# A change to a kernel

A Trainium2 kernel in Tile. Each change is traced through the code before it is run; then its result is given, and at the end why.

## The inputs

From the reference program:

~~~python
D_MODEL = 1024
BATCH = 1
SEQ = 1024
DEPTH = 1
PLE_DIM = 256
HEAD_DIM = 64
DIFF_HEADS = 4
DIFF_QK = 2 * HEAD_DIM
DIFF_V = 2 * HEAD_DIM
DIFF_WIDTH = DIFF_HEADS * DIFF_V
DIL_HEADS = 8
DIL_WIDTH = DIL_HEADS * HEAD_DIM
DIL_PATTERNS = ((128, 1), (512, 4), (2048, 16))
MIX_WIDTH = DIFF_WIDTH + DIL_WIDTH
Q_BLOCK = 128
NORM_EPS = 1e-6
MASK_VALUE = -1e30
IN_SPLIT_SIZES = (
    DIFF_HEADS * DIFF_QK,
    DIFF_HEADS * DIFF_QK,
    DIFF_WIDTH,
    DIL_WIDTH,
    DIL_WIDTH,
    DIL_WIDTH,
    MIX_WIDTH,
)
IN_WIDTH = sum(IN_SPLIT_SIZES)
IN_SPLIT_IDX = tuple(int(v) for v in np.cumsum(IN_SPLIT_SIZES)[:-1])
kernel_name = "hymba_diff_dilated_alibi_ple_encoder"
_drawn_inputs = setup_inputs
def setup_inputs(seed: int = 0) -> dict:
    key = jax.random.key(seed)
    ks = jax.random.split(key, 20)
    f32 = jnp.float32
    def gain(k, n):
        return 1.0 + 0.02 * jax.random.normal(k, (DEPTH, n), f32)
    return {
        "x": jax.random.normal(ks[0], (BATCH, SEQ, D_MODEL), f32),
        "p": jax.random.normal(ks[1], (DEPTH, BATCH, SEQ, PLE_DIM), f32),
        "mix_norm_g": gain(ks[2], D_MODEL),
        "w_in": jax.random.normal(ks[3], (DEPTH, D_MODEL, IN_WIDTH), f32) * D_MODEL ** -0.5,
        "diff_q_norm_g": gain(ks[4], HEAD_DIM),
        "diff_k_norm_g": gain(ks[5], HEAD_DIM),
        "lambda_q1": 0.1 * jax.random.normal(ks[6], (DEPTH, HEAD_DIM), f32),
        "lambda_k1": 0.1 * jax.random.normal(ks[7], (DEPTH, HEAD_DIM), f32),
        "lambda_q2": 0.1 * jax.random.normal(ks[8], (DEPTH, HEAD_DIM), f32),
        "lambda_k2": 0.1 * jax.random.normal(ks[9], (DEPTH, HEAD_DIM), f32),
        "diff_sub_norm_g": gain(ks[10], DIFF_V),
        "dil_q_norm_g": gain(ks[11], HEAD_DIM),
        "dil_k_norm_g": gain(ks[12], HEAD_DIM),
        "w_out": jax.random.normal(ks[13], (DEPTH, MIX_WIDTH, D_MODEL), f32) * MIX_WIDTH ** -0.5,
        "ple_norm_g": gain(ks[14], D_MODEL),
        "w_ple_gate": jax.random.normal(ks[15], (DEPTH, D_MODEL, D_MODEL), f32) * D_MODEL ** -0.5,
        "w_ple_proj": jax.random.normal(ks[16], (DEPTH, PLE_DIM, D_MODEL), f32) * PLE_DIM ** -0.5,
    }
def setup_inputs(seed=0):
    import zlib
    import numpy as np
    out = dict(_drawn_inputs(seed))
    spreads = {}
    factors = {'mix_norm_g': 4.633,
     'diff_q_norm_g': 8.0,
     'diff_k_norm_g': 8.0,
     'lambda_q1': 7.445,
     'lambda_k2': 8.0,
     'diff_sub_norm_g': 24.464,
     'dil_q_norm_g': 8.0,
     'dil_k_norm_g': 8.0,
     'ple_norm_g': 200.0,
     'p': 3.675,
     'w_ple_gate': 5.254,
     'w_ple_proj': 3.681}
    for name, (base, spread) in spreads.items():
        noise = np.random.default_rng([zlib.crc32(name.encode()), seed]).standard_normal(out[name].shape)
        drawn = base * np.exp(spread * noise) if base else spread * noise
        out[name] = __import__('jax').numpy.asarray(drawn.astype(out[name].dtype))
    for name, factor in factors.items():
        out[name] = (out[name] * factor).astype(out[name].dtype)
    return out
~~~

## The kernel

This version passes the check below. Parts that the changes do not touch are left out, as marked.

~~~python
from contextlib import ExitStack
import concourse.bass as bass
import concourse.tile as tile
from concourse import mybir
from concourse.masks import make_identity
from concourse._compat import with_exitstack
F32 = mybir.dt.float32
F32R = mybir.dt.float32r
F16 = mybir.dt.float16
I32 = mybir.dt.int32
AF = mybir.ActivationFunctionType
ALU = mybir.AluOpType
AX = mybir.AxisListType
PSUM = bass.MemoryType.PSUM
DRAM = bass.MemoryType.DRAM
P = 128
S = 1024
D = 1024
NT = 8
EPS = 1e-6
LAM_INIT = 0.2
BIG = 3.0e38
LD_EARLY = 3000
ZW_EARLY = 500
ZP = (5, 5)
Z_PRO = 64
ZP_LATE = 300
Z_ORDER = (0, 1, 4, 5, 6, 7, 2, 3)
WARM = 12
R_PRI = 200
F_PRI = 200
K_PRI = 200
MU = "GVVGGVGV"
MAN3 = 'PAGDS'
MAN2 = "PG"
ENG = {"P": mybir.EngineType.PE, "D": mybir.EngineType.DVE, "A": mybir.EngineType.Activation, "G": mybir.EngineType.Pool, "S": mybir.EngineType.SP}
W2_ENG = "VGVG"
MU2 = "GGGV"
OUT_AT = 2
SUM_AT = 12
SPLIT_AT = 6
TURN_WAIT = 5
FOLD_AT = 1
CL_AT = {(1, 3): (0, 1), (0, 0): (2,)}
LAG = 2
AHEAD = 2
FS = (1, 4, 3)
FILL0 = 55
BITS = 2
Y_IN = {22: (0, 0), 23: (0, 1), 24: (1, 0), 25: (1, 1), 29: (2, 0), 30: (2, 1)}
ZW_AT = 13
Y_AT = (5, 9, 21)
Y_FIRST = (11, 15, 21)
JOIN_AT = 20
GATE_AT = 8
GATE_Y = 5
ZS_AT = 3
YS_AT = 3
SPLIT_Y = 3
ZT = ((6, 8), (4, 8), (6, 8), (6, 10), (6, 40))
C_G1, C_G2, C_BQ, C_BK, C_DQ, C_DK, C_SUB = 0, 8, 16, 17, 18, 19, 20
NVEC = 21
@with_exitstack
def tile_hybrid_layer(ctx: ExitStack, tc, xT, w_att, w_z, w_o, w_g, w_p, pT, vec, lamv, tdil, tdiff, outT):
    nc = tc.nc
    V, A, G, T = nc.vector, nc.scalar, nc.gpsimd, nc.tensor
    cst = ctx.enter_context(tc.tile_pool(name="cst", bufs=1, reuse_waits="tile"))
    drm = ctx.enter_context(tc.tile_pool(name="drm", bufs=1, space=DRAM))
    small = ctx.enter_context(tc.tile_pool(name="small", bufs=2, reuse_waits="tile"))
    ident = cst.tile([P, P], F32, name="ident")
    make_identity(nc, ident)
    ones = cst.tile([P, 1], F32, name="ones")
    V.memset(ones, 1.0)
    warm = cst.tile([P, 1], F32, name="warm")
    A.activation(warm, ones, AF.Exp)
    vec_sb = cst.tile([P, NVEC], F32, name="vec_sb")
    nc.sync.dma_start(vec_sb, vec)
    qgain = cst.tile([P, 2], F32, name="qgain")
    V.tensor_scalar_mul(qgain[:, 0:1], vec_sb[:, C_BQ : C_BQ + 1], -0.125)
    V.tensor_scalar_mul(qgain[:, 1:2], vec_sb[:, C_DQ : C_DQ + 1], -0.125)
    neglam = cst.tile([P, 1], F32, name="neglam")
    rstd = cst.tile([P, NT], F32, name="rstd")
    r2 = cst.tile([P, NT], F32, name="r2")
    def newton_start(y, a):
        V.tensor_scalar(out=y.bitcast(I32), in0=a.bitcast(I32), scalar1=1, scalar2=None, op0=ALU.arith_shift_right)
        yield
        V.tensor_scalar(out=y.bitcast(I32), in0=y.bitcast(I32), scalar1=-1.0, scalar2=float(0x5F3759DF), op0=ALU.mult, op1=ALU.add)
        yield
    def newton_steps(y, a, tmp, steps=3):
        yield from newton_start(y, a)
        for _ in range(steps):
            V.tensor_tensor(out=tmp, in0=y, in1=y, op=ALU.mult)
            yield
            V.scalar_tensor_tensor(out=tmp, in0=tmp, scalar=-0.5, in1=a, op0=ALU.mult, op1=ALU.mult)
            yield
            V.scalar_tensor_tensor(out=y, in0=tmp, scalar=1.5, in1=y, op0=ALU.add, op1=ALU.mult)
            yield
    def newton(y, a, tmp):
        for _ in newton_steps(y, a, tmp):
            pass
    qk_d = {n: drm.tile([4, P, 2, S], F32, name=f"{n}_d") for n in ("bq", "bk", "dq", "dk")}
    bv_d = drm.tile([S, 8, 128], F32, name="bv_d")
    dv_d = drm.tile([S, 4, 256], F32, name="dv_d")
    zs_d = drm.tile([3, P, S], F32, name="zs_d")
    rs_d = drm.tile([NT, P], F32, name="rs_d")
    st_d = drm.tile([4, 8, S], F32, name="st_d")
    f_d = drm.tile([2, 8, S], F32, name="f_d")
    split_last = {}
    def split(hi, lo, src, engine=None):
        A.copy(hi, src)
        engine = engine or V
        split_last[engine is G] = engine.tensor_sub(lo, src, hi.bitcast(F32)).ins
    def pool(name, bufs=1, **kw):
        return tc.tile_pool(name=name, bufs=bufs, reuse_waits="tile", **kw)
    for side, n in (("left", 40), ("right", 120)):
        pad = ctx.enter_context(pool(f"pad_{side}", side=side)).tile([P, n], F32, name=f"pad_{side}")
        G.memset(pad[:, 0:1], 0.0)
    stats = cst.tile([P, 4, 64], F32, name="stats")
    hpool = ctx.enter_context(pool("hpool"))
    def h_tile(name):
        return hpool.tile([P, S], F32R, tag="h", bufs=16, name=name)
    h_hi, h_lo = {}, {}
    for d in range(8):
        h_hi[d], h_lo[d] = h_tile(f"h_hi_{d}"), h_tile(f"h_lo_{d}")
    def load_parts(q, k, nq, nk, ft, rows):
        for a in range(2):
            half = slice(64 * a, 64 * a + 64)
            nc.sync.dma_start(q[half].bitcast(F32), qk_d[nq][ft, rows, a, :])
            nc.sync.dma_start(k[half].bitcast(F32), qk_d[nk][ft, rows, :, :])
    def qk_scale(n):
        return {"bq": qgain[:, 0:1], "dq": qgain[:, 1:2], "bk": vec_sb[:, C_BK : C_BK + 1], "dk": vec_sb[:, C_DK : C_DK + 1]}[n]
    def qk_factor(n, ss, g, tiles=range(NT)):
        ts_, m = slice(tiles[0], tiles[-1] + 1), len(tiles)
        name = f"{n}_{tiles[0]}"
        fac = small.tile([P, NT, g], F32, tag="fac", name=f"fac_{name}")
        tmp = small.tile([P, NT, g], F32, tag="factmp", name=f"factmp_{name}")
        ssn = small.tile([P, NT, g], F32, tag="facs", name=f"facs_{name}")
        V.tensor_mul(ssn[:, ts_], ss[:, ts_], r2[:, ts_, None].broadcast_to([P, m, g]))
        V.tensor_scalar(out=ssn[:, ts_], in0=ssn[:, ts_], scalar1=1.0 / 64, scalar2=EPS, op0=ALU.mult, op1=ALU.add)
        newton(fac[:, ts_], ssn[:, ts_], tmp[:, ts_])
        V.tensor_mul(fac[:, ts_], fac[:, ts_], rstd[:, ts_, None].broadcast_to([P, m, g]))
        return fac
    with ExitStack() as pa:
        wpr = pa.enter_context(pool("wpr"))
        wp = pa.enter_context(pool("wp"))
        rw = pa.enter_context(pool("rw"))
        px = ExitStack()
        xp = px.enter_context(pool("xp"))
        ps_mm = [pa.enter_context(pool(f"ps_mm{n}", n, space=PSUM)) for n in (2, 4)]
        ps_t = pa.enter_context(pool("ps_t1", 2, space=PSUM))
        acc = xp.tile([P, S], F32, name="acc")
        CH = ["bq", "bk"]
        COL = [0, 512, 1024]
        def eng1(k):
            return G if k == "G" else V
        def w_raw(c, b):
            return wpr.tile([P, 2, 512], F32, tag="wraw", bufs=4, name=f"wr_{c}_{b}")
        def w_split(src, name):
            wh = wp.tile([P, 512], F32R, tag="whi", bufs=13, name=f"wh_{name}")
            wl = wp.tile([P, 512], F32R, tag="wlo", bufs=13, name=f"wl_{name}")
            split(wh, wl, src)
            return wh, wl
        def x_tile(name):
            return xp.tile([P, 512], F32, tag="x", bufs=7, name=name)
        def cut_tile(name):
            return up.tile([P, 512], F32R, tag="cut", bufs=5, name=name)
        def finish_v(t, ps):
            for half in range(2):
                vt = cut_tile(f"bv_{t}_{half}").rearrange("p (h a w) -> p h a w", a=2, w=64)
                v = ps[:, half * 256 : half * 256 + 256].rearrange("p (h w) -> p h w", w=64)
                A.activation(vt[:, :, 0, :], v, AF.Copy, scale=rstd[:, t : t + 1])
                V.scalar_tensor_tensor(out=vt[:, :, 1, :], in0=v, scalar=rstd[:, t : t + 1], in1=vt[:, :, 0, :].bitcast(F32), op0=ALU.mult, op1=ALU.subtract)
                nc.sync.dma_start(bv_d[t * P : (t + 1) * P, half * 4 : half * 4 + 4].rearrange("t h w -> t (h w)"), vt.rearrange("p h a w -> p (h a w)").bitcast(F32))
        def qk_sums(c, t, raw, ss):
            sq = up.tile([P, 512], F32, tag="sq", bufs=2, name=f"sq_{c}_{t}")
            A.activation(sq, raw, AF.Square)
            V.reduce_sum(ss[:, t, :], sq.rearrange("p (g w) -> p g w", g=8), axis=AX.X)
        def qk_finish(c, raws, ss, tiles):
# ... lines 179 to 181 left out
            for i, t in enumerate(tiles):
# ... lines 183 to 185 left out
                tp = ps_t.tile([P, 4, P], F32, tag="t", name=f"tp_{n}_{t}")
# ... lines 187 to 194 left out
        pw = ps_t.tile([P, 4, P], F32, tag="t", name="warm_up")
        for n in range(WARM):
            T.matmul(pw[:, 0, :], ident, ident, start=True, stop=True)
        def mm(ps, t, d, w):
            ts_ = slice(t * P, (t + 1) * P)
            wh, wl = w
            T.matmul(ps, h_hi[d][:, ts_], wh, start=(d == 0), stop=False)
            T.matmul(ps, h_hi[d][:, ts_], wl, start=False, stop=False)
            T.matmul(ps, h_lo[d][:, ts_], wh, start=False, stop=(d == 7))
        ps0 = [ps_mm[t > 1].tile([P, 512], F32, tag="mm", name=f"mm_0_{t}") for t in range(6)]
        ps0 += [ps_t.tile([P, 512], F32, tag="t", name=f"mm_0_{t}") for t in (6, 7)]
        wr0 = {}
        for d in range(8):
# ... lines 208 to 211 left out
            for half in range(2):
# ... lines 213 to 223 left out
                else:
                    sqx = xp.tile([P, 512], F32, tag="sq", bufs=2, name=f"sqx_{d}_{half}")
# ... lines 226 to 229 left out
        lam_all = xp.tile([P, 512], F32, tag="s1", bufs=1, name="lam_all")
# ... lines 231 to 234 left out
        lsum = small.tile([P, 2], F32, name="lsum")
# ... lines 236 to 241 left out
        with tc.high_priority(offset=R_PRI):
            pst = ps_t.tile([P, 4, P], F32, tag="t", name="tp_ms")
# ... lines 244 to 246 left out
            ms = small.tile([P, NT], F32, name="ms")
            mst = small.tile([P, NT], F32, name="mst")
# ... lines 249 to 253 left out
        def rows(c, t, ps, ss):
            raw = rw.tile([P, 512], F32, tag="raw", bufs=14, name=f"raw_{c}_{t}")
            A.copy(raw, ps)
            qk_sums(c, t, raw, ss)
            return raw
        ss = small.tile([P, NT, 8], F32, tag="ss", name="ss_0")
        raws = {t: rows(0, t, ps0[t], ss) for t in range(NT)}
        def load_chunk(c):
            wr = [w_raw(c, b) for b in range(4)]
            for b in range(4):
                nc.sync.dma_start(wr[b], w_att[2 * b * P : (2 * b + 2) * P, COL[c] : COL[c] + 512].rearrange("(a p) n -> p a n", p=P))
            return wr
        def chunk(c, wr, done):
            ws = [w_split(wr[d // 2][:, d % 2, :], f"{c}_{d}") for d in range(8)]
            for t in range(NT):
                ps = ps_mm[t % 3 > 0].tile([P, 512], F32, tag="mm", name=f"mm_{c}_{t}")
                for d in range(8):
                    mm(ps, t, d, ws[d])
                done(t, ps)
# ... lines 273 to 276 left out
        ss1 = small.tile([P, NT, 8], F32, tag="ss", name="ss_1")
        raws1 = {}
        def done_k(t, ps):
            raws1[t] = rows(1, t, ps, ss1)
            if t % 4 == 3:
                with tc.high_priority(offset=K_PRI):
                    qk_finish(1, raws1, ss1, (0, 1, 2, 3) if t == 3 else (4, 5, 6, 7))
        chunk(1, wr1, done_k)
        pst2 = ps_t.tile([P, 4, P], F32, tag="t", name="tp_rs")
        T.transpose(pst2[0:NT, 0, :], rstd, ident)
        rrow = small.tile([P, P], F32, tag="row", name="rrow")[0:NT, :]
# ... lines 288 to 290 left out
    o_d = drm.tile([2, 4, P, S], F32, name="o_d")
    with ExitStack() as pb:
# ... lines 293 to 308 left out
        waiting = []
        chain = []
        turns, turns_done = [], []
        def turn_part():
            if turns and next(turns[0], "end") == "end":
                turns.pop(0)
                turn_part()
        def bit(n=1):
            for _ in range(n):
                if chain and next(chain[0], "end") == "end":
                    chain.pop(0)
        def proj():
            wr, ws = {}, {}
            def load_w(c, d):
                wr[c, d] = wpr.tile([P, 512], F32, tag="wraw", bufs=4, name=f"w2r_{c}_{d}")
                nc.sync.dma_start(wr[c, d], w_att[d * P : (d + 1) * P, 1536 + c * 512 : 2048 + c * 512])
            def split_w(c, d):
                wh = wph.tile([P, 512], F32R, tag="whi", bufs=8, name=f"w2h_{c}_{d}")
                wl = wpl.tile([P, 512], F32R, tag="wlo", bufs=8, name=f"w2l_{c}_{d}")
                split(wh, wl, wr.pop((c, d)), G if c and W2_ENG[d % 4] == "G" else V)
                ws[c, d] = wh, wl
                n = 8 * c + d + 4
                if n < 24:
                    load_w(*divmod(n, 8))
            def v_out(t, ps):
                for a in range(2):
                    vt = aq.tile([P, 2, 2, P], F32R, tag="qkhi" if a else "qklo", bufs=2, name=f"v2_{t}_{a}")
                    v = ps[:, a * 256 : a * 256 + 256].rearrange("p (h w) -> p h w", w=P)
                    A.activation(vt[:, :, 0, :], v, AF.Copy, scale=rstd[:, t : t + 1])
                    V.scalar_tensor_tensor(out=vt[:, :, 1, :], in0=v, scalar=rstd[:, t : t + 1], in1=vt[:, :, 0, :].bitcast(F32), op0=ALU.mult, op1=ALU.subtract)
                    nc.sync.dma_start(dv_d[t * P : (t + 1) * P, 2 * a : 2 * a + 2].rearrange("t h w -> t (h w)"), vt.rearrange("p h a w -> p (h a w)").bitcast(F32))
            def rows_out(c, t, ps, ss, raws):
                g = 2 * c + t // 4
                assert 4 * g + t % 4 < 6 or divmod(4 * g + t % 4 - 6, 4) in turns_done
                raw = ap_.tile([P, 512], F32, tag="raw", bufs=6, name=f"raw2_{c}_{t}")
                A.copy(raw, ps)
                sq = ap_.tile([P, 512], F32, tag="sq", bufs=1, name=f"sq2_{c}_{t}")
                G.tensor_mul(sq, raw, raw)
                raws.append((raw, sq))
            def rows_sum(t, ss, raws):
                V.reduce_sum(ss[:, t % 4, :], raws[t % 4][1].rearrange("p (g w) -> p g w", g=8), axis=AX.X)
            def scale(g, ss, raws):
                n, ts_ = ("dq", "dk")[g // 2], slice(4 * (g % 2), 4 * (g % 2) + 4)
                fac, ssn, tmp = (small.tile([P, 4, 8], F32, tag=k, name=f"{k}_{n}{g}") for k in ("fac", "facs", "factmp"))
# ... lines 353 to 377 left out
            def cut(g, p_, fh, tp):
                n, t0 = ("dq", "dk")[g // 2], 512 * (g % 2) + 256 * p_
                gain = qk_scale(n)
                tv = tp.rearrange("p f a w -> p f (a w)")
                hi, lo = (aq.tile([P, 2, 256], F32R, tag=f"qk{k}", bufs=2, name=f"{k}2_{g}_{p_}_{fh}") for k in ("hi", "lo"))
                A.activation(hi, tv, AF.Copy, scale=gain)
                V.scalar_tensor_tensor(out=lo, in0=tv, scalar=gain, in1=hi.bitcast(F32), op0=ALU.mult, op1=ALU.subtract)
                for s_, tl in enumerate((hi, lo)):
                    nc.sync.dma_start(qk_d[n][2 * fh : 2 * fh + 2, :, s_, t0 : t0 + 256].rearrange("f p t -> p f t"), tl.bitcast(F32))
            def turned(g, raws):
                for _ in range(TURN_WAIT):
                    yield
                for p_ in range(2):
                    for fh in range(2):
                        tp = ps_t.tile([P, 2, 2, P], F32, tag="t", name=f"tp2_{g}_{p_}_{fh}")
# ... lines 393 to 405 left out
            for c in range(3):
                for t in range(8):
                    if c < 2 and t % 4 == 0:
                        ss, raws = small.tile([P, 4, 8], F32, tag="ss", name=f"ss2_{c}_{t}"), []
                    ps = ps_m.tile([P, 512], F32, tag="m", name=f"mm2_{c}_{t}")
# ... lines 411 to 431 left out
        def filler(n):
            for _ in range(n):
                next(fill, None)
                for w in list(waiting):
                    w[0] -= 1
                    if w[0] == 0:
                        waiting.remove(w)
                        w[1]()
        kn = np_.tile([P, 2, S + 128], F32R, name="kn")
        vn = np_.tile([P, 9, P], F32R, name="vn")
# ... lines 442 to 446 left out
        def load_qk(h):
            if h > 7:
                return
            ft, rows = h // 2, slice(64 * (h % 2), 64 * (h % 2) + 64)
            qn[h] = np_.tile([P, S], F32R, tag="qn", name=f"qn_{h}")
            load_parts(qn[h], kn[:, :, 64 : 64 + S], "bq", "bk", ft, rows)
            tb[h, 0] = tbp.tile([P, 768], F32, tag="tb1", bufs=1, name=f"tb1_{h}")
            nc.sync.dma_start(tb[h, 0], tdil[h][:, 0:768])
        def load_v(h):
            if h > 7:
                return
            nc.sync.dma_start(vn[64:128, 0, :].bitcast(F32), bv_d[0:64, h, :])
            nc.sync.dma_start(vn[:, 1:8, :].bitcast(F32), bv_d[64 : 64 + 7 * P, h, :].rearrange("(j p) w -> p j w", p=P))
            nc.sync.dma_start(vn[0:64, 8, :].bitcast(F32), bv_d[S - 64 : S, h, :])
            vc[h] = bpa.tile([P, 4, 2, P], F32R, tag="vc", bufs=2, name=f"vc_{h}")
            for r in range(4):
                nc.sync.dma_start(vc[h][:, r].bitcast(F32), bv_d[:, h, :].rearrange("(a p r) w -> r p a w", a=2, r=4)[r])
        def load_t(h):
            if h > 7:
                return
            tb[h, 1] = tbq.tile([P, 384], F32, tag="tb2", bufs=1, name=f"tb2_{h}")
            nc.sync.dma_start(tb[h, 1], tdil[h][:, 768:1152])
        def classes(h, part):
            if part == 0:
                qc[h] = cq.tile([P, 4, 256], F32R, tag="qc", name=f"qc_{h}")
                kc[h] = cq.tile([P, 2, 4, 256], F32R, tag="kc", name=f"kc_{h}")
                G.tensor_copy(qc[h], qn[h].bitcast(F32).rearrange("p (j r) -> p r j", r=4))
            else:
                src = kn[:, part - 1, 64 : 64 + S].bitcast(F32).rearrange("p (j r) -> p r j", r=4)
                (V if h == 0 or part == 1 else G).tensor_copy(kc[h][:, part - 1], src)
# ... lines 477 to 479 left out
        def scores(i):
# ... lines 481 to 483 left out
            ps = ps_s.tile([P, 2, 256], F32, tag="s", name=f"s{kind}_{h}_{u}")
            sp = bpa.tile([P, 2, 256], F32, tag="sp", bufs=4, name=f"e{kind}_{h}_{u}")
# ... lines 486 to 492 left out
        def column(i, a):
            h, kind, u = units[i]
            return 16 * u + 2 * h + a if kind else 8 * h + 2 * u + a
        def table(i, a):
            h, kind, u = units[i]
            o = 128 - a * P if kind else 256 if (u, a) == (0, 0) else 512 if (u, a) == (3, 1) else 0
            return tb[h, kind][:, o : o + 256]
        def least(i):
            if i >= last or units[i][1:] == (0, 4):
                return
            kind = units[i][1]
            sp, ps = es[i]
            for a in range(2):
                col = column(i, a)
                V.tensor_tensor_reduce(out=sp[:, a, :], in0=ps[:, a, :], in1=table(i, a), scale=1.0, scalar=BIG, op0=ALU.add, op1=ALU.min, accum_out=stats[:, 2 * kind, col : col + 1])
        def exps(i):
            if i >= last or units[i][1:] == (0, 4):
                return
            kind = units[i][1]
            sp, _ = es[i]
            for a in range(2):
                col = column(i, a)
                A.activation(sp[:, a, :], sp[:, a, :], AF.Exp, bias=stats[:, 2 * kind, col : col + 1], scale=-1.0, accum_out=stats[:, 2 * kind + 1, col : col + 1])
        def turn(i):
            h, kind, u = units[i]
            pt = ps_t.tile([P, 4, P], F32, tag="t", name=f"t{kind}_{h}_{u}")
            ph = bpb.tile([P, 4, P], F32R, tag="ph", bufs=3, name=f"ph{kind}_{h}_{u}")
            pl = bp.tile([P, 4, P], F32R, tag="pl", bufs=3, name=f"pl{kind}_{h}_{u}")
# ... lines 521 to 539 left out
        def turn_lo(i):
            pt, ph, pl, nb = pts.pop(i)
            V.tensor_sub(pl[:, nb, :], pt[:, nb, :], ph[:, nb, :].bitcast(F32))
            pvs[i] = ph, pl
        def fold(i, po, cols, dsts):
            h, kind, u = units[i]
            own = slice(64 * (h % 2), 64 * (h % 2) + 64)
            other = slice(64 - 64 * (h % 2), 128 - 64 * (h % 2))
            tmp = bp.tile([P, 512], F32, tag="fold", bufs=2, name=f"f{kind}_{h}_{u}")
            A.copy(tmp[own, cols], po[other, cols])
            for dst, cs in dsts:
                V.tensor_add(dst[own], po[own, cs], tmp[own, cs])
        def values(i):
# ... lines 553 to 556 left out
            if u == 0:
                oo[h, kind] = bpb.tile([P, S], F32, tag="os", bufs=2, name=f"oo{kind}_{h}")
            out = oo[h, kind]
            ph, pl = pvs.pop(i)
            if kind:
                if u % 2 == 0:
                    pos[0] = ps_o.tile([P, 512], F32, tag="o", name=f"o2_{h}_{u}")
# ... lines 564 to 572 left out
            else:
                for a in range(2 if u < 4 else 1):
                    j = 2 * u + a
                    if j % 3 == 0:
                        pos[0] = ps_o.tile([P, 512], F32, tag="o", name=f"o1_{h}_{j}")
# ... lines 578 to 586 left out
        def fold1(i, j, po, out, own):
            h = units[i][0]
            if j == 2:
                fold(i, po, slice(128, 512), [(out[:, 0:384], slice(128, 512))])
                return
            if j == 5:
                extras[h] = bp.tile([P, 2, P], F32, tag="extra", bufs=1, name=f"extra_{h}")
            m, w = (0, 384) if j == 5 else (1, 256)
            fold(i, po, slice(0, 128 + w), [(out[:, 384 * (m + 1) : 384 * (m + 1) + w], slice(128, 128 + w)), (extras[h][:, m, :], slice(0, 128))])
            cs = slice(384 * (m + 1) - 128, 384 * (m + 1))
            G.tensor_add(out[own, cs], out[own, cs], extras[h][own, m, :])
# ... lines 598 to 601 left out
                values(i - LAG)
                filler(FS[2])
                return
            h, kind, u = units[i]
            scores(i + AHEAD)
            filler(FS[0])
            least(i + AHEAD)
            bit(2)
            turn(i)
            if (kind, u) in CL_AT and 0 < h + kind < 8:
                for part in CL_AT[kind, u]:
                    classes(h + kind, part)
            exps(i + AHEAD)
            filler(FS[1])
            turn_lo(i)
            bit(2)
            turn_part()
            values(i - LAG)
            turn_part()
            bit(2)
            filler(FS[2] - i % 2)
            if (kind, u) == (0, 1):
                load_qk(h + 1)
            if kind and u == LAG - 1:
                load_v(h + 1)
            if (kind, u) == (1, 3 - AHEAD + 1):
                load_t(h + 1)
        filler(1)
        load_qk(0)
        load_v(0)
        load_t(0)
        filler(FILL0 - 1)
        with tc.manual_schedule(engines={ENG[e] for e in MAN2}):
            for part in range(3):
                classes(0, part)
            for i in range(AHEAD):
                scores(i)
                least(i)
                exps(i)
            for i in range(last + LAG + FOLD_AT + 1):
                step(i)
            filler(10000)
            bit(100)
            while turns:
                turn_part()
    a_d = drm.tile([3, P, S], F32, name="a_d")
    yd_d = drm.tile([6, 2, P, 2, 512], F32, name="yd_d")
    ah = ctx.enter_context(pool("ah", side="right"))
    ps_z = ctx.enter_context(pool("ps_z", 2, space=PSUM))
    ps_t = ctx.enter_context(pool("ps_t3", 2, space=PSUM))
    ps_s = [ctx.enter_context(pool("ps_s3", 2, space=PSUM)), ctx.enter_context(pool("ps_s4", 1, space=PSUM))]
    ps_o = ctx.enter_context(pool("ps_o3", 1, space=PSUM))
    y = [{}, {}]
    held, wo = {}, {}
    with ExitStack() as pb:
        zr = pb.enter_context(pool("zr"))
        zw = [pb.enter_context(pool("zw0")), pb.enter_context(pool("zw1"))]
        vp = pb.enter_context(pool("vp"))
        zq = pb.enter_context(pool("zq"))
        vdp = pb.enter_context(pool("vdp"))
        zp = pb.enter_context(pool("zp", 2))
        kp = pb.enter_context(pool("kp", side="right"))
        lp = pb.enter_context(pool("lp", side="right"))
        kp2 = pb.enter_context(pool("kp2", side="right"))
        xp = pb.enter_context(pool("edp", side="right"))
        bp = pb.enter_context(pool("cp", side="right"))
        td = lp.tile([P, 2048], F16, tag="td", bufs=1, name="td")[:, 0:1920]
        with tc.high_priority(offset=LD_EARLY):
            nc.sync.dma_start(td, tdiff)
        qs, ks, vd = {}, {}, {}
        def load_q(hd, i):
            qs[hd, i] = t = lp.tile([P, 2, 256], F32R, tag="qs", bufs=4, name=f"qs_{hd}_{i}")
            for a in range(2):
                nc.sync.dma_start(t[64 * a : 64 * a + 64].bitcast(F32), qk_d["dq"][hd, :, a, i * 256 : i * 256 + 256].rearrange("(c p) t -> p c t", c=2))
        def load_khi(hd, a):
            if a == 0:
                ks[hd, "hi"] = (vp if hd % 2 else kp).tile([P, 2, S], F32R, tag=f"kh{hd % 2}", name=f"kh_{hd}")
            nc.sync.dma_start(ks[hd, "hi"][64 * a : 64 * a + 64].bitcast(F32), qk_d["dk"][hd, :, 0, :].rearrange("(c p) t -> p c t", c=2))
        def load_klo(hd, c):
            ks[hd, c] = t = (kp2 if hd % 2 else kp).tile([P, S], F32R, tag="kl", bufs=2, name=f"kl_{hd}_{c}")
            for a in range(2):
                nc.sync.dma_start(t[64 * a : 64 * a + 64].bitcast(F32), qk_d["dk"][hd, 64 * c : 64 * c + 64, 1, :])
        def load_vd(hd, b):
            vd[hd, b] = t = vdp.tile([P, 4, 2, P], F32R, tag="vd", bufs=3, name=f"vd_{hd}_{b}")
            nc.sync.dma_start(t.rearrange("p j a w -> p j (a w)").bitcast(F32), dv_d[b * 512 : (b + 1) * 512, hd, :].rearrange("(j p) w -> p j w", p=P))
        with tc.high_priority(offset=LD_EARLY):
            load_q(0, 0)
            load_khi(0, 0)
            load_khi(0, 1)
            load_klo(0, 0)
            load_klo(0, 1)
            load_q(0, 1)
            load_vd(0, 0)
            load_vd(0, 1)
            load_q(0, 2)
        ring = [0]
        def s_tile(shape, name):
            ring[0] += 1
            return ps_s[ring[0] % 3 == 0 or len(ring) > 1].tile(shape, F32, tag="s", name=name)
        rb = zq.tile([P, S], F32, tag="rb", bufs=1, name="rb")
        def f_row(k, h, half):
            if k == 0:
                return f_d[0, h : h + 1, half * 512 : half * 512 + 512].broadcast_to([64, 512])
            return f_d[1].rearrange("h t -> (h t)").rearrange("(o r g j) -> o g r j", o=1, r=4, g=8)[:, h, :, half * P : half * P + P].broadcast_to([64, 4, P])
        def y_load(i, half):
            o = []
            for k in range(2):
                ot = zp.tile([P, 512], F32, tag="od", bufs=6, name=f"od{k}_{i}_{half}")
                fb = zp.tile([P, 512], F32, tag="fb", bufs=2, name=f"fb{k}_{i}_{half}")
                if k == 0:
                    nc.sync.dma_start(ot, o_d[k, i][:, half * 512 : half * 512 + 512])
                else:
                    nc.sync.dma_start(ot.rearrange("p (r j) -> p r j", r=4), o_d[k, i].rearrange("p (r j) -> p r j", r=4)[:, :, half * P : half * P + P])
                for m in range(2):
                    dst = fb[64 * m : 64 * m + 64, :]
                    nc.sync.dma_start(dst if k == 0 else dst.rearrange("p (r j) -> p r j", r=4), f_row(k, 2 * i + m, half))
                o.append((ot, fb))
            return o
        def y_out(i, half, y, other):
            hi, lo = other.bitcast(F32R), y.bitcast(F32R)
            A.copy(hi, y)
            V.tensor_sub(lo, y, hi.bitcast(F32))
            for s_, t in enumerate((other, y)):
                pending.append([YS_AT, lambda s_=s_, t=t: nc.sync.dma_start(yd_d[i, half][:, s_, :], t)])
        def y_tile(i, half):
            t = h_tile(f"y_{i}_{half}").rearrange("p (a t) -> p a t", a=2)
            y[half][i] = t[:, 0, :], t[:, 1, :]
            return t
        def y_in(i, half):
            nc.sync.dma_start(y_tile(i, half).bitcast(F32), yd_d[i, half])
        def y_join(o):
            ov = o[0][0].rearrange("p (j r) -> p r j", r=4)
            return [lambda t=t: G.tensor_mul(t[0], t[0], t[1]) for t in o] + [lambda: G.tensor_add(ov, ov, o[1][0].rearrange("p (r j) -> p r j", r=4))]
        pending = []
        last_z = {}
        def zpath():
            raws, ws = {}, {}
            def load_w(m):
                n, half = divmod(m, 2)
                if n < 10:
                    raws[m] = zr.tile([P, 4, P], F32, tag="zraw", bufs=3, name=f"zraw_{m}")
                    nc.sync.dma_start(raws[m], (w_z[Z_ORDER[n]] if n < 8 else w_o[n - 8])[:, 4 * half : 4 * half + 4])
            def split_hi(m):
                if m in raws:
                    ws[m] = [zw[m % 3 > 0].tile([P, 4, P], F32R, tag="zw", bufs=4 if m % 3 else 2, name=f"z{k}_{m}") for k in ("hi", "lo")]
                    A.copy(ws[m][0], raws[m])
            def split_lo(m):
                if m in raws:
                    hi, lo = ws[m]
                    G.tensor_sub(lo, raws.pop(m), hi.bitcast(F32))
                    pending.append([6, lambda: load_w(m + 3)])
            def gate(f, h, ps, o):
                hs = slice(h * 512, h * 512 + 512)
                zt = zq.tile([P, 512], F32, tag="zt", bufs=2, name=f"zt_{f}_{h}")
                A.activation(zt, ps, AF.Tanh, scale=0.5)
                V.scalar_tensor_tensor(out=zt, in0=zt, scalar=1.0, in1=ps, op0=ALU.add, op1=ALU.mult)
                if f == 3:
                    last_z[h] = zt
                elif f < 4:
                    pending.append([ZS_AT, lambda: nc.sync.dma_start(zs_d[f, :, hs], zt)])
                else:
                    pending.append([GATE_Y, lambda: gate_y(f, h, zt, o)])
            def gate_y(f, h, zt, o):
                G.tensor_mul(o[0][0], o[0][0], zt)
                pending.append([SPLIT_Y, lambda: y_out(f - 4, h, o[0][0], o[1][0])])
            jobs = [(f - 4, h) for f in Z_ORDER if f >= 4 for h in range(2)]
            joins = {}
            def join_in():
                if jobs:
                    i, h = jobs.pop(0)
                    joins[i, h] = y_load(i, h)
            with tc.high_priority(offset=LD_EARLY):
                for m in range(3):
                    load_w(m)
            for m in range(2):
                with tc.high_priority(offset=0 if m else ZW_EARLY):
                    split_hi(m)
                    split_lo(m)
            yield
            def weights_at(m, at):
                pending.append([at, lambda: split_hi(m)])
                pending.append([at + 4, lambda: split_lo(m)])
            def z_products(n, h, ps, ds):
                hs = slice(h * 512, h * 512 + 512)
                for d in ds:
                    hi, lo = (w[:, d % 4, :] for w in ws[2 * n + d // 4])
                    T.matmul(ps, hi, h_hi[d][:, hs], start=(d == 0), stop=False)
                    yield
                    T.matmul(ps, hi, h_lo[d][:, hs], start=False, stop=False)
                    yield
                    T.matmul(ps, lo, h_hi[d][:, hs], start=False, stop=(d == 7))
                    if d < ds[-1]:
                        yield
            def z_done(n, f, h, ps, o):
                V.tensor_mul(ps, ps, rb[:, h * 512 : h * 512 + 512])
                pending.append([GATE_AT if n < 7 else 3, lambda: gate(f, h, ps, o)])
            for n, f in enumerate(Z_ORDER[:7]):
                for h in range(2):
                    weights_at(2 * n + 2 + h, ZW_AT)
                    ps = ps_z.tile([P, 512], F32, tag="z", name=f"psz_{f}_{h}")
                    o = None
                    if f >= 4:
                        for _ in merge:
                            pass
                        if (f - 4, h) not in joins:
                            join_in()
                            at = Y_FIRST
                        else:
                            at = Y_AT
                        o = joins.pop((f - 4, h))
                        for a_, piece in zip(at, y_join(o)):
                            pending.append([a_, piece])
                        pending.append([JOIN_AT, join_in])
                    yield from z_products(n, h, ps, range(8))
                    z_done(n, f, h, ps, o)
                    yield
            n, f = 7, Z_ORDER[7]
            ps = [ps_z.tile([P, 512], F32, tag="z", name=f"psz_{f}_{h}") for h in range(2)]
# ... lines 820 to 830 left out
            for f in range(2):
                for half in range(2):
                    held[f, half] = (ps_s[0] if f else ps_z).tile([P, 512], F32, tag="s" if f else "z", name=f"pso_{f}_{half}")
# ... lines 834 to 846 left out
        def out_products(f, half, d):
            hi, lo = (w[:, d % 4, :] for w in wo[f][d // 4])
            xh, xl = y[half][d]
            ps = held[f, half]
            T.matmul(ps, hi, xh, start=(d == 0), stop=False)
            yield
            T.matmul(ps, hi, xl, start=False, stop=False)
            yield
            T.matmul(ps, lo, xh, start=False, stop=(d == 7))
            yield
        TAGS = ("ss", "fac", "facs", "factmp")
        def merge_dil():
            sv = stats.rearrange("p a c -> p (a c)")
            for a in range(2):
                pt = s_tile([P, P], name=f"pstat_{a}")
                T.transpose(pt, sv[:, a * P : (a + 1) * P], ident)
                row = small.tile([P, P], F32, tag="row", name=f"srow_{a}")
# ... lines 864 to 866 left out
            for k in range(4):
                n[k] = small.tile([P, 64], F32, tag=TAGS[k], name=f"mrg{k}")
# ... lines 869 to 873 left out
            def nat(t):
                return t.rearrange("p (j r) -> p r j", r=4)
            def cls(t):
                return t.rearrange("p (r j) -> p r j", r=4)
            nm1, l1, nm2, l2 = nat(n[0]), nat(n[1]), cls(n[2]), cls(n[3])
            w = [small.tile([P, 4, 16], F32, tag=TAGS[i], name=f"mw{i}") for i in range(4)]
# ... lines 880 to 895 left out
            f1 = small.tile([P, 64], F32, bufs=1, name="f1")
            f2 = small.tile([P, 64], F32, bufs=1, name="f2")
# ... lines 898 to 905 left out
        def z_part(n):
            for _ in range(n):
                next(zgen, None)
                for p in list(pending):
                    p[0] -= 1
                    if p[0] == 0:
                        pending.remove(p)
                        p[1]()
        def head(hd):
            if hd not in heads:
                heads[hd] = [small.tile([P, 8], F32, tag=f"d{n}", name=f"{n}_{hd}") for n in ("l0", "ssq", "sub")]
            return heads[hd]
        def scores(g, c):
# ... lines 919 to 923 left out
            sp = xp.tile([P, S], F32, tag="ed", bufs=5, name=f"ed_{hd}_{i}_{c}")
            nm = small.tile([P, 2], F32, tag=f"nm{c}", name=f"nm_{hd}_{i}_{c}")
# ... lines 926 to 933 left out
        def exps(g, c):
            if not 0 <= g < 32:
                return
            hd, i = divmod(g, 8)
            sp, nm = es[g, c]
            l = heads[hd][0][:, i : i + 1] if c == 0 else small.tile([P, 1], F32, tag="dl1", name=f"l1_{hd}_{i}")
            A.activation(sp, sp, AF.Exp, bias=nm[:, 1:2], scale=-1.0, accum_out=l)
            es[g, c] = sp, l
        def combine(g):
            if not 0 <= g < 32:
                return
            (w, l0), (e1, l1) = es[g, 0], es[g, 1]
            cc = small.tile([P, 1], F32, tag="dc", name=f"dc_{g}")
            V.reciprocal(cc, l1)
            V.tensor_scalar(out=cc, in0=cc, scalar1=neglam, scalar2=l0, op0=ALU.mult, op1=ALU.mult)
            A.activation(e1, e1, AF.Copy, scale=cc)
            for hs in (slice(0, 512), slice(512, 1024)):
                G.tensor_add(w[:, hs], w[:, hs], e1[:, hs])
        def turn(g, b):
            if not 0 <= g < 32:
                return
            k, qo = g // 2, slice((g % 2) * P, (g % 2) * P + P)
            if g % 2 == 0:
                ph[k, b] = bp.tile([P, 4, 256], F32R, tag="phd", bufs=3, name=f"phd_{k}_{b}")
                pl[k, b] = bp.tile([P, 4, 256], F32R, tag="pld", bufs=3, name=f"pld_{k}_{b}")
            pt = ps_t.tile([P, 4, P], F32, tag="t", name=f"td_{g}_{b}")
            for j in range(4):
                T.transpose(pt[:, j, :], es[g, 0][0][:, (4 * b + j) * P : (4 * b + j + 1) * P], ident)
            A.copy(ph[k, b][:, :, qo], pt)
            pts[b] = pt
        pts = {}
        def turn_lo(g, b):
            if not 0 <= g < 32:
                return
            k, qo = g // 2, slice((g % 2) * P, (g % 2) * P + P)
            V.tensor_sub(pl[k, b][:, :, qo], pts[b], ph[k, b][:, :, qo].bitcast(F32))
        pos = {}
        def values(k, b):
            if not 0 <= k < 16:
                return
            hd, i = divmod(2 * k, 8)
            v = vd[hd, b]
            if b == 0:
                pos[k] = ps_o.tile([P, 256], F32, tag="o", name=f"od_{k}")
            po = pos[k]
            for j in range(4):
                T.matmul(po, v[:, j, 0, :], ph[k, b][:, j, :], start=(b == 0 and j == 0), stop=False)
                T.matmul(po, v[:, j, 0, :], pl[k, b][:, j, :], start=False, stop=False)
                T.matmul(po, v[:, j, 1, :], ph[k, b][:, j, :], start=False, stop=(b == 1 and j == 3))
            if b == 1:
                if i == 0:
                    heads["a"] = ah.tile([P, S], F32, tag="asb", name=f"asb_{hd}")
                sq = bp.tile([P, 256], F32, tag="sqd", bufs=1, name=f"sqd_{k}")
                asb = heads["a"]
                def after():
                    A.activation(sq, po, AF.Square)
                    if hd == 3 and i >= 4:
                        V.tensor_mul(asb[:, i * P : (i + 2) * P], po, last_z[1][:, (i - 4) * P : (i - 2) * P])
                    else:
                        A.copy(asb[:, i * P : (i + 2) * P], po)
                    if i == 6 and hd < 3:
                        pending.append([3, lambda: nc.sync.dma_start(a_d[hd], asb)])
                slot.append(after)
                pos[k] = sq
        def sums(k):
            if not 0 <= k < 16:
                return
            hd, i = divmod(2 * k, 8)
            ssq = heads[hd][1]
            pss = ps_o.tile([P, 2], F32, tag="o", name=f"pss_{k}")
            for a in range(2):
                T.matmul(pss[:, a : a + 1], pos[k][:, a * P : (a + 1) * P], ones, start=True, stop=True)
            V.tensor_copy(ssq[:, i : i + 2], pss)
        facs = {}
        def factors(hd, t0=0, t1=8, E=G):
            l0, ssq, sub = (t[:, t0:t1] for t in heads[hd])
            E.tensor_mul(l0, l0, l0)
            yield
            E.tensor_scalar_mul(l0, l0, 128 * EPS)
            yield
            E.tensor_add(sub, ssq, l0)
            yield
            E.tensor_scalar_mul(sub, sub, 1.0 / 128)
            fac = small.tile([P, 8], F32, tag="dfac", name=f"dfac_{hd}_{t0}")[:, t0:t1]
            tmp = small.tile([P, 8], F32, tag="dtmp", name=f"dtmp_{hd}_{t0}")[:, t0:t1]
            if E is V:
                yield from newton_steps(fac, sub, tmp)
            else:
                for _ in newton_start(fac, sub):
                    pass
                for n in range(3):
                    G.tensor_mul(tmp, fac, fac)
                    yield
                    G.tensor_mul(tmp, tmp, sub)
                    yield
                    G.tensor_scalar(out=tmp, in0=tmp, scalar1=-0.5, scalar2=1.5, op0=ALU.mult, op1=ALU.add)
                    yield
                    G.tensor_mul(fac, fac, tmp)
                    yield
            E.tensor_scalar_mul(fac, fac, 0.5 * (1.0 - LAM_INIT))
            for t in range(t0, t1):
                facs[hd, t] = fac[:, t - t0 : t - t0 + 1]
        def spread_fac(hd, half):
            pt = s_tile([P, 512], name=f"pfac_{hd}_{half}")
            for t in range(4):
                T.transpose(pt[:, t * P : (t + 1) * P], facs[hd, 4 * half + t].broadcast_to([P, P]), ident)
            return pt
        ga = {}
        def y_diff_in(hd, half):
            hs = slice(half * 512, half * 512 + 512)
            at = zp.tile([P, 512], F32, tag="od", bufs=6, name=f"ya_{hd}_{half}")
            zs = zp.tile([P, 512], F32, tag="fb", bufs=2, name=f"yz_{hd}_{half}")
            nc.sync.dma_start(at, a_d[hd, :, hs])
            nc.sync.dma_start(zs, zs_d[hd, :, hs])
            ga[hd, half] = at, zs
        def y_diff(hd, half):
            at, zs = ga[hd, half]
            V.scalar_tensor_tensor(out=at, in0=spread_fac(hd, half), scalar=vec_sb[:, C_SUB : C_SUB + 1], in1=at, op0=ALU.mult, op1=ALU.mult)
            G.tensor_mul(at, at, zs)
            if hd < 2:
                pending.append([SPLIT_Y, lambda: y_out(4 + hd, half, at, zs)])
        def y_split(i, half, src):
            y_tile(i, half)
            hi, lo = y[half][i]
            A.copy(hi, src)
            V.tensor_sub(lo, src, hi.bitcast(F32))
        def y_last(half):
            hs = slice(half * 512, half * 512 + 512)
            t = heads["a"][:, hs]
            V.scalar_tensor_tensor(out=t, in0=spread_fac(3, half), scalar=vec_sb[:, C_SUB : C_SUB + 1], in1=t, op0=ALU.mult, op1=ALU.mult)
            y_split(7, half, t)
        small_ops = []
        def bit(n=1):
            for _ in range(n):
                if small_ops and next(small_ops[0], "end") == "end":
                    small_ops.pop(0)
        slot = []
        def fetch(g):
            hd, i = divmod(g, 8)
            if i % 2 == 0:
                n = 4 * hd + i // 2 + 3
                if n < 16:
                    load_q(*divmod(n, 4))
            if hd < 3:
                if i in (1, 2):
                    load_khi(hd + 1, i - 1)
                elif i in (3, 4):
                    load_klo(hd + 1, i - 3)
                elif i == 5:
                    load_vd(hd + 1, 0)
            if hd and i == 2:
                load_vd(hd, 1)
        def step(g):
            k = g // 2
            zp_ = ZP[0], ZP[1] + (g % 3 == 0)
            if g >= 31:
                zp_ = ZT[g - 31]
            for f in slot:
                f()
            slot.clear()
            scores(g + 1, 0)
            bit(BITS)
            z_part(zp_[0])
            exps(g + 1, 0)
            combine(g)
            bit(BITS)
            turn(g - 1, 0)
            turn(g - 1, 1)
            if g % 2:
                sums(k - 2)
                if g in (11, 19, 27):
                    small_ops.append(factors((g - 11) // 8))
                elif g == 31:
                    small_ops.append(factors(3, 0, 4, V))
                elif g == 35:
                    for _ in factors(3, 4, 8, V):
                        pass
            scores(g + 1, 1)
            turn_lo(g - 1, 0)
            turn_lo(g - 1, 1)
            bit(BITS)
            if g % 2:
                values(k - 1, 0)
            else:
                values(k - 2, 1)
            bit(BITS)
            if g < 32:
                fetch(g)
            z_part(zp_[1])
            if g in Y_IN:
                y_diff_in(*Y_IN[g])
            if g - 1 in Y_IN:
                y_diff(*Y_IN[g - 1])
            if g in (32, 33):
                y_split(6, g - 32, ga[2, g - 32][0])
            if g == 33:
                bit(100)
                G.tensor_mul(heads["a"][:, 0:512], heads["a"][:, 0:512], last_z[0])
            if g == 34:
                y_last(0)
            bit(BITS)
            exps(g + 1, 1)
        next(zgen)
        nc.sync.dma_start(rb, rs_d.rearrange("(o a) b -> o (a b)", o=1).broadcast_to([P, S]))
        next(merge)
        small_ops.append(merge)
        with tc.high_priority(offset=-ZP_LATE):
            z_part(Z_PRO)
        with tc.manual_schedule(engines={ENG[e] for e in MAN3}):
            scores(0, 0)
            exps(0, 0)
            scores(0, 1)
            exps(0, 1)
            for g in range(36):
                step(g)
            z_part(1000)
    x1_d = drm.tile([8, P, S], F32, name="x1_d")
    r2_d = drm.tile([NT, P], F32, name="r2_d")
    with ExitStack() as pc:
        hp = [None, pc.enter_context(pool("hp1"))]
# ... lines 1154 to 1161 left out
        def c_tile(name):
            cycle[0] += 1
            i = cycle[0] % 6
            return (ps_s[1], ps_o, ps_z, ps_z, ps_s[0], ps_s[0])[i - 1].tile([P, 512], F32, tag="sozzss"[i - 1], name=name)
        def p_tile(shape, name):
            return ps_t.tile(shape, F32, tag="t", name=name)
        def stage(name, src, q=nc.sync):
            t = inp.tile([P, 512], F32, tag="in", bufs=8, name=name)
            q.dma_start(t, src)
            return t
        def raw_in(src, f, nm):
            raw = wq.tile([P, 8, P], F32, tag="raw", bufs=2, name=f"wr_{nm}_{f}")
            nc.sync.dma_start(raw, src[f])
            return raw
        def fixed(src, f, nm, raw=None, engine=None):
            raw = raw or raw_in(src, f, nm)
            hi = wq.tile([P, 8, P], F32R, tag="hi", bufs=2, name=f"wh_{nm}_{f}")
            lo = wq.tile([P, 8, P], F32R, tag="lo", bufs=2, name=f"wl_{nm}_{f}")
            split(hi, lo, raw, engine)
            return hi, lo
        def pair(p, tag, bufs, name):
            t = p.tile([P, 2, 512], F32R, tag=tag, bufs=bufs, name=f"{tag}_{name}")
            return t[:, 0, :], t[:, 1, :]
        def product(ps, w, x, ds, first, last):
            hi, lo = w
            for d in ds:
                xh, xl = x[d]
                T.matmul(ps, hi[:, d, :], xh, start=(d == first), stop=False)
                T.matmul(ps, hi[:, d, :], xl, start=False, stop=False)
                T.matmul(ps, lo[:, d, :], xh, start=False, stop=(d == last))
        h = [{}, {}]
        acc = st.tile([P, S], F32, name="acc2")
        xins = {}
        def x_in(f, half):
            xins[f, half] = stage(f"xin_{f}_{half}", xT[f * P : (f + 1) * P, half * 512 : half * 512 + 512])
        def out_x1(f, half, ps):
# ... lines 1198 to 1200 left out
            x1 = x1p.tile([P, 512], F32, tag="x1", bufs=4, name=f"x1_{f}_{half}")
# ... lines 1202 to 1209 left out
            else:
                sq = sqp.tile([P, 512], F32, tag="sq2", bufs=2, name=f"sq2_{f}_{half}")
# ... lines 1212 to 1234 left out
        def norm2():
# ... lines 1236 to 1238 left out
            ms = small.tile([P, NT], F32, name="ms2")
            mst = small.tile([P, NT], F32, name="mst2")
            rs2 = small.tile([P, NT], F32, name="rs2")
# ... lines 1242 to 1245 left out
            row = small.tile([P, P], F32, tag="row", name="rrow2")[0:NT, :]
            V.tensor_copy(row, pt)
            nc.sync.dma_start(r2_d, row)
            rb2 = ah.tile([P, S], F32, tag="asb", name="rb2")
# ... lines 1250 to 1252 left out
        for half in range(2):
# ... lines 1254 to 1259 left out
        def out_gate(f, half, ps, pl):
            x1 = stage(f"x1b_{f}_{half}", x1_d[f, :, half * 512 : half * 512 + 512], A)
            gt = x1p.tile([P, 512], F32, tag="x1", bufs=4, name=f"gt_{f}_{half}")
            last = (f, half) == (7, 1)
            for c in range(2 if last else 1):
                cs = slice(c * 256, c * 256 + 256) if last else slice(0, 512)
                hs = slice(half * 512 + cs.start, half * 512 + cs.stop)
                V.tensor_mul(gt[:, cs], ps[:, cs], rb2[:, hs])
                A.activation(gt[:, cs], gt[:, cs], AF.Tanh, scale=0.5)
                V.scalar_tensor_tensor(out=gt[:, cs], in0=gt[:, cs], scalar=1.0, in1=pl[:, cs], op0=ALU.add, op1=ALU.mult)
                V.tensor_add(gt[:, cs], gt[:, cs], x1[:, cs])
                (A if c else nc.sync).dma_start(outT[f * P : (f + 1) * P, hs], gt[:, cs])
        rb2 = None
        for f in range(8):
            w = fixed(w_g, f, "g")
            if f % 4 == 0:
                wpr = ep.tile([P, 4, 2, P], F32, tag="wpr", bufs=1, name=f"wpr_{f}")
                A.dma_start(wpr, w_p[f // 4])
                wph, wpl = (ep.tile([P, 4, 2, P], F32R, tag=f"wp{k}", bufs=1, name=f"wp{k}_{f}") for k in ("hi", "lo"))
# ... lines 1279 to 1309 left out
    def blocks(w):
        k, n = w.shape
        return np.ascontiguousarray(w.reshape(k // P, P, n // P, P).transpose(2, 1, 0, 3))
    def by_four(w):
        k, n = w.shape
        t = w.reshape(k // P, P, n // 512, 4, P).transpose(2, 1, 3, 0, 4)
        return np.ascontiguousarray(t)
    def col(v):
        return v.reshape(-1, P).T
# ... lines 1319 to 1337 left out
def kernel(**inputs):
# ... lines 1339 to 1345 left out
    for name, a in _arrange(inputs).items():
        a = _np.ascontiguousarray(a)
        arrays[f"in_{name}_dram"] = a
        args.append(nc.dram_tensor(f"in_{name}_dram", a.shape, _mybir.dt.from_np(a.dtype), kind="ExternalInput").ap())
    args.append(nc.dram_tensor("out_0_dram", (D, S), _mybir.dt.float32, kind="ExternalOutput").ap())
# ... lines 1351 to 1355 left out
~~~

## The check

Each version is built for the chip and then run in the instruction-level simulator with its race detector on. The run must end, and the outputs must be finite and agree with the reference within bounds. A version can fail by a data race, a semaphore race, a deadlock, NaN or inf, wrong values, a read of memory that it has not written, or a refusal by the build. The simulator fills memory that was never written with NaN and refuses most reads of bytes that still belong to an earlier tile. Tile gives a tile its slot at its first write; tiles of one tag take their slots in the order in which the code first writes them, while other ready work may be reordered; a deadlock over slots is found when the kernel is built.

## Change 1, to the kernel above

~~~diff
--- before.py
+++ after.py
@@ -55,8 +55,8 @@
 GATE_AT = 8
 GATE_Y = 5
 ZS_AT = 3
-YS_AT = 3
-SPLIT_Y = 3
+YS_AT = 6
+SPLIT_Y = 9
 ZT = ((6, 8), (4, 8), (6, 8), (6, 10), (6, 40))
 C_G1, C_G2, C_BQ, C_BK, C_DQ, C_DK, C_SUB = 0, 8, 16, 17, 18, 19, 20
 NVEC = 21
~~~

### Trace

1. The diff has one hunk with two constants.
   - `YS_AT` goes from 3 to 6. It is the countdown in `y_out` before the `nc.sync.dma_start(yd_d[i, half][:, s_, :], t)` stores, which read the `od` and `fb` slots of pool `zp`.
   - `SPLIT_Y` goes from 3 to 9. It is the countdown before `y_out` itself, in `gate_y` and in `y_diff`.
   - No shape, bank or operand changes, only the place in program order where these instructions are written.

2. Clock. Each pass of `z_part` calls `next(zgen, None)`, then takes one off every entry of `list(pending)`. An entry appended while the list is walked is first counted on the next pass, and counting continues even when `zgen` is exhausted. From `y_diff` or `gate_y` to the store the delay was 3 + 3 = 6 passes and is now 9 + 6 = 15.

3. Gate path: can a store now fall behind the `join_in` that reuses its `od` slot?
   - One (n, h) group is 24 passes, numbered 0 to 23, with `z_done` on pass 23.
   - `GATE_AT = 8` counts pass 23 itself, so `gate` falls on pass 30 and `gate_y` on 35. `y_out` moves from 38 to 44 and the store from 41 to 50, which is pass 2 of group j+2.
   - Each join takes two `od` tiles out of 6, so join j+3 reuses job j's slots. It is loaded from group j+2 by `pending.append([JOIN_AT, join_in])`, on pass 19 there.
   - Pass 2 precedes pass 19, so `JOIN_AT = 20` closes this.

4. `fb` slots on the gate path: `y_join` reads them on passes 4 and 8 (10 and 14 for the first job). The next load is on pass 19. `y_out` is given `o[0][0]` and `o[1][0]`, both `od` tiles, so the longer delays do not hold `fb` here.

5. Crossing from jobs to the diff heads, on `od`.
   - `z_part(64)` plus steps 0 to 21 make 64 + 220 + 8 = 292 passes. The eighth job is group 11, with `z_done` on pass 287, `gate` on 294, `gate_y` on 299, `y_out` on 308 and the stores on 314.
   - Job 6 stores on pass 290, before `y_diff_in(0, 0)` at the end of g=22 (302 passes done).
   - Four `ya` tiles at g=22 to 25 plus job 7's two make six, equal to `bufs=6`. No `od` conflict follows.

6. Diff path on `fb`, which has `bufs=2`. `Y_IN = {22: (0, 0), 23: (0, 1), 24: (1, 0), 25: (1, 1), ...}`. Each `y_diff_in` writes one new `yz` tile by a load on `nc.sync`.
   - g=22: `yz_0_0` takes one slot.
   - g=23: `yz_0_1` takes the other. Then `y_diff(0, 0)` appends `[SPLIT_Y, lambda: y_out(4 + hd, half, at, zs)]`.
   - g=24: `yz_1_0` needs the slot of `yz_0_0`. Is `yz_0_0` finished by then?

7. Counting g=24: `zp_ = ZP[0], ZP[1] + (g % 3 == 0)` gives 5 and 6, so 11 passes run before `y_diff_in(1, 0)`.
   - Before the change, `y_out` ran on pass 3 and the stores on pass 6, both ahead of the load.
   - Now `y_out` runs on pass 9. It writes `hi` into `zs` (`other.bitcast(F32R)`) and appends the stores with 6. Passes 10 and 11 leave 4.
   - The load `nc.sync.dma_start(zs, zs_d[hd, :, hs])` for `yz_1_0` is therefore written first. The store of `yz_0_0` to `yd_d` comes four passes later, within the first `z_part(5)` of g=25.

8. Can the later store overtake the load? Both are on `nc.sync`, and the loop stands under `tc.manual_schedule(engines={ENG[e] for e in MAN3})` with `MAN3 = 'PAGDS'`, whose S is SP. SP therefore keeps code order. The load waits for a free `fb` slot. `yz_0_0` is released only after all its accessors, the store included, and that store is behind the load on SP. `yz_0_1` cannot free its slot either: its `y_diff` is called at g=24 after this load, and its store is later still. The wait is a cycle that no timing can break.

9. Remaining place: the `hd == 2` tiles make no `y_out` call (`if hd < 2`), so their slots gain no delay. `yd_d` is read back through `y_in`, whose calls are in left-out lines; nothing rests on them.

10. Weighing: the gate path keeps its order, while the two-slot `fb` tag at g=24 forms a slot cycle through the SP queue on every schedule that keeps the manual order. The forecast is a deadlock over slots, expected when the kernel is built, before any value is computed.

Verdict before the run: it deadlocks (chance of passing: 4 in 100).

### Result

The version deadlocked.

~~~text
DeadlockException: Deadlock detected!
Tile yz_1_0_7040 (needed by I-7042, InstDMACopy from kernel.py::1047) is waiting for a slot of tag 'fb' of pool 'zp' (bufs=2); all of that tag's slots are held by yz_0_0_6861, yz_0_1_6950.
If the tiles on a line above must be live at the same time, raise bufs= for their tag or give some of them another tag.
  line 1351, in kernel: with _tile.TileContext(nc, schedule_with_timeline_sim=True) as tc:
~~~

## Trying a fix

Steps 6 to 8 already found it: the message's `yz_1_0_7040`, needed by the load I-7042, waits on `fb` (bufs=2) of pool `zp`, held by `yz_0_0_6861` and `yz_0_1_6950`. The `SPLIT_Y` line serves both paths; only `y_diff` needs a total within 10 passes.

~~~diff
--- before.py
+++ after.py
@@ -58,4 +58,5 @@
 YS_AT = 6
 SPLIT_Y = 9
+SPLIT_D = 3
 ZT = ((6, 8), (4, 8), (6, 8), (6, 10), (6, 40))
 C_G1, C_G2, C_BQ, C_BK, C_DQ, C_DK, C_SUB = 0, 8, 16, 17, 18, 19, 20
@@ -1052,5 +1053,5 @@
             G.tensor_mul(at, at, zs)
             if hd < 2:
-                pending.append([SPLIT_Y, lambda: y_out(4 + hd, half, at, zs)])
+                pending.append([SPLIT_D, lambda: y_out(4 + hd, half, at, zs)])
         def y_split(i, half, src):
             y_tile(i, half)
~~~

On the diff path the stores now fall 3 + 6 = 9 passes after `y_diff`. Step 24 has 11 passes and step 25 has 10 before their loads, so both stores precede them on SP. The gate path keeps 15. The last diff store moves from pass 349 to 352; a `y_in` in left-out lines that is written between these would be a new fault, but the eighth z job only starts at pass 336, so this is unlikely. No space is added. Chance of passing: 89 in 100.

The patched version passed the check.

The run confirms that writing the diff stores ahead of the reusing loads removes the deadlock; the passing run tested both hunks together, and the patched version was not run on a chip. The patch cures the fault. It gives up part of the change: in `y_diff` the countdown to `y_out` is back at 3, for a total of 9 passes instead of 15. At g=25 one pass of margin is left. The forecast's remark on `y_in` was a guess at left-out lines, marked unlikely. With passes numbered from 0, as in the trace and in the figure 336, the last diff store moves from pass 348 to pass 351, not from 349 to 352.

## Why change 1 failed

Tile lets a new tile take a slot only after all uses of the tile that held it. When the load into the new tile and the last reader of the old one are DMAs on a queue held in code order, the reader has to be written first, or a further slot has to be free.

The order comes from `tc.manual_schedule` with S in `MAN3`. Before the change the short countdowns protected these lines: 3 + 3 = 6 passes fitted into every step between a `y_diff` and the load that reuses its `fb` slot.

On a chip. The build stops while the instructions are being ordered, so no program exists and nothing reaches a chip.

The trace in hindsight. The verdict before the run was right. Steps 6 to 8 decided it, and they hold. Step 9 set aside the `y_in` calls in left-out lines, and the deadlock did not depend on them.

To carry over. When a countdown that places a tile's last reader is lengthened, count whether that reader is still written before the load that reuses its slot. If both are DMAs on one queue held in code order, a reader written later closes a slot cycle, unless another slot of the tag can come free for the load.
